# A change to a kernel

A Trainium2 kernel in Tile. Each change is traced through the code before it is run; then its result is given, and at the end why.

## The inputs

From the reference program:

~~~python
D_MODEL = 1024
BATCH = 1
SEQ = 512
DEPTH = 2
N_BRANCH = 4
BRANCH_W = 256
SGU_GROUPS = 4
SGU_GD = BRANCH_W // SGU_GROUPS
SGU_CHUNK = 128
ATT_HEADS = 4
ATT_HD = 64
IDX_HEADS = 8
IDX_HD = 64
TOPK_MAX = 256
QBLOCK = 128
ROPE_THETA = 10000.0
MLSTM_HEADS = 4
MLSTM_HD = 64
MLSTM_CHUNK = 128
CONV_WIDTH = 3
D_FF = 4 * D_MODEL
EPS = 1e-6
SPLIT_SIZES = (
    BRANCH_W, BRANCH_W,
    ATT_HEADS * ATT_HD, ATT_HEADS * ATT_HD, ATT_HEADS * ATT_HD,
    IDX_HEADS * IDX_HD, IDX_HD, IDX_HEADS,
    MLSTM_HEADS * MLSTM_HD, MLSTM_HEADS * MLSTM_HD, MLSTM_HEADS * MLSTM_HD, MLSTM_HEADS * MLSTM_HD,
    MLSTM_HEADS, MLSTM_HEADS,
    BRANCH_W, BRANCH_W, BRANCH_W,
    N_BRANCH * D_MODEL,
)
IN_W = sum(SPLIT_SIZES)
kernel_name = "hybrid_gated_parallel_mixers"
_drawn_inputs = setup_inputs
def setup_inputs(seed: int = 0) -> dict:
    key = jax.random.key(seed)
    ks = jax.random.split(key, 20)
    f32 = jnp.float32
    def nrm(k, shape, scale):
        return jax.random.normal(k, shape, f32) * scale
    def gain(k, shape):
        return 1.0 + 0.02 * jax.random.normal(k, shape, f32)
    f_bias = jnp.linspace(3.0, 6.0, MLSTM_HEADS, dtype=f32)[None, :] + 0.1 * jax.random.normal(ks[11], (DEPTH, MLSTM_HEADS), f32)
    return {
        "x": nrm(ks[0], (BATCH, SEQ, D_MODEL), 1.0),
        "ln_mix": gain(ks[1], (DEPTH, D_MODEL)),
        "w_in": nrm(ks[2], (DEPTH, D_MODEL, IN_W), D_MODEL ** -0.5),
        "sgu_norm": gain(ks[3], (DEPTH, BRANCH_W)),
        "sgu_w": nrm(ks[4], (DEPTH, SGU_GROUPS, SGU_CHUNK, SGU_CHUNK), SGU_CHUNK ** -0.5),
        "sgu_b": gain(ks[5], (DEPTH, SGU_GROUPS, SGU_CHUNK)),
        "q_norm": gain(ks[6], (DEPTH, ATT_HD)),
        "k_norm": gain(ks[7], (DEPTH, ATT_HD)),
        "kidx_norm": gain(ks[8], (DEPTH, IDX_HD)),
        "mlstm_i_bias": nrm(ks[10], (DEPTH, MLSTM_HEADS), 0.1),
        "mlstm_f_bias": f_bias,
        "mlstm_norm": gain(ks[12], (DEPTH, MLSTM_HEADS * MLSTM_HD)),
        "conv_w": nrm(ks[13], (DEPTH, CONV_WIDTH, BRANCH_W), CONV_WIDTH ** -0.5),
        "w_branch": nrm(ks[14], (DEPTH, N_BRANCH, BRANCH_W, D_MODEL), BRANCH_W ** -0.5),
        "w_out": nrm(ks[15], (DEPTH, D_MODEL, D_MODEL), D_MODEL ** -0.5),
        "ln_mlp": gain(ks[16], (DEPTH, D_MODEL)),
        "w_up": nrm(ks[17], (DEPTH, D_MODEL, D_FF), D_MODEL ** -0.5),
        "w_down": nrm(ks[18], (DEPTH, D_FF, D_MODEL), D_FF ** -0.5),
    }
def setup_inputs(seed=0):
    import zlib
    import numpy as np
    out = dict(_drawn_inputs(seed))
    spreads = {}
    factors = {'sgu_norm': 8.0,
     'sgu_b': 6.31,
     'q_norm': 8.0,
     'k_norm': 8.0,
     'kidx_norm': 6.444,
     'mlstm_i_bias': 8.0,
     'mlstm_norm': 7.934}
    for name, (base, spread) in spreads.items():
        noise = np.random.default_rng([zlib.crc32(name.encode()), seed]).standard_normal(out[name].shape)
        drawn = base * np.exp(spread * noise) if base else spread * noise
        out[name] = __import__('jax').numpy.asarray(drawn.astype(out[name].dtype))
    for name, factor in factors.items():
        out[name] = (out[name] * factor).astype(out[name].dtype)
    return out
~~~

## The kernel

This version passes the check below.

~~~python
from contextlib import ExitStack
import numpy as np
import concourse.bass as bass
import concourse.tile as tile
from concourse import mybir
F32 = mybir.dt.float32
F32R = mybir.dt.float32r
BF16 = mybir.dt.bfloat16
AF = mybir.ActivationFunctionType
ALU = mybir.AluOpType
AX = mybir.AxisListType
PSUM = bass.MemoryType.PSUM
P = 128
D = 1024
T = 512
NL = 2
KD = D // P
NC = T // P
FF = 4096
EPS = 1e-6
SENT = -3.4e38
NEG = -3.0e38
NWARM = 10
WB = (2, 3)
BIG = 1e30
COL = dict(a_u=0, a_v=256, b_q=512, b_k=768, b_v=1024, b_qi=1280, b_ki=1792, b_wi=1856,
           c_q=1864, c_k=2120, c_v=2376, c_o=2632, c_i=2888, c_f=2892, d_b=2896,
           d_c=3152, d_x=3408, g=3664)
G1 = list(range(COL["b_qi"], COL["b_qi"] + 512))
G2 = (list(range(COL["b_ki"], COL["b_ki"] + 72)) + list(range(COL["c_i"], COL["c_i"] + 8))
      + list(range(COL["b_q"], COL["b_q"] + 256)))
G3 = list(range(COL["b_k"], COL["b_k"] + 512))
G4 = list(range(COL["c_v"], COL["c_v"] + 512))
G5 = list(range(COL["a_v"], COL["a_v"] + 256))
GATE_ORDER = (0, 3, 2, 1)
def chunk_plan():
    plan = []
    def tok(cols, kk):
        for k in range(0, KD, kk):
            plan.append(("w_in", (k * P, (k + kk) * P), cols))
    def fm(c0):
        plan.append(("w_in", (0, D), list(range(c0, c0 + P))))
    tok(G1, 2)
    tok(G2, 2)
    tok(G3, 2)
    for n in ("c_q", "c_k"):
        fm(COL[n]); fm(COL[n] + P)
    tok(G4, 2)
    tok(G5, 4)
    fm(COL["a_u"]); fm(COL["a_u"] + P)
    for i in range(2):
        for n in ("d_c", "d_x", "d_b"):
            fm(COL[n] + i * P)
    for n in GATE_ORDER:
        for m in range(KD):
            g0 = COL["g"] + n * D + m * P
            plan.append(("gate", n, m, list(range(g0, g0 + P))))
    for m in range(KD):
        plan.append(("w_out", (0, D), list(range(m * P, m * P + P))))
    for hf in range(2):
        for j in range(16):
            f0 = hf * 2048 + j * P
            plan.append(("w_up", (0, D), list(range(f0, f0 + P))))
        for m in range(KD):
            for q in range(2):
                r0 = hf * 2048 + q * D
                plan.append(("w_down", (r0, r0 + D), list(range(m * P, m * P + P))))
    return plan
WCH = 10 * P
def chunk_shape(ch):
    if ch[0] == "gate":
        return 10, P
    return (ch[1][1] - ch[1][0]) // P, len(ch[2])
CO = {}
_o = 0
for _n, _w in (("ident", 128), ("tri", 128), ("negP", 128), ("bigP", 128), ("bigT", 128),
               ("cos", 256), ("sin", 256)):
    CO[_n] = (_o, _o + _w)
    _o += _w
NCONST = _o
LO = {}
_o = 0
for _n, _w in (("ln_mix", 8), ("ln_mlp", 8), ("sgu_norm", 2), ("mlstm_norm", 2), ("conv", 6),
               ("qn", 64), ("qn_s", 64), ("kn", 64), ("kn_s", 64), ("xn", 64), ("xn_s", 64),
               ("ib", 4), ("fb", 4)):
    LO[_n] = (_o, _o + _w)
    _o += _w
NLP = _o
class Paced:
    def __init__(self, tc, eng, at):
        self._tc, self._eng, self._at = tc, eng, at
        self._dep = mybir.DependencyInfo(mybir.DependencyClass.NoSync, mybir.DependencyReason.SCHED_ONLY)
    def __getattr__(self, name):
        f = getattr(self._eng, name)
        def call(*a, **k):
            r = f(*a, **k)
            if self._at["side"] and self._at["mm"] is not None:
                self._tc.add_manual_dep(ins_of(r), ins_of(self._at["mm"]).name, self._dep, reason="pace")
            return r
        return call
def ins_of(r):
    return getattr(r, "ins", r)
def trunk(tc, x_in, wall, consts, lps, sgus, out):
    nc = tc.nc
    at = dict(mm=None, side=False)
    V, S, G, T_ = (Paced(tc, e, at) for e in (nc.vector, nc.scalar, nc.gpsimd, nc.tensor))
    HP = tc.high_priority
    plan = chunk_plan()
    with ExitStack() as es:
        def pool(name, **kw):
            return es.enter_context(tc.tile_pool(name=name, bufs=1, **kw))
        cpool, hpool, wpool = pool("cpool"), pool("hpool"), pool("wpool")
        psum = pool("psum", space=PSUM)
        PSB = dict(mm=4, ms=4)
        def mmtile(name, tag="mm"):
            return psum.tile([P, 512], F32, name=name, tag=tag, bufs=PSB[tag])
        x_dram = [x_in] + [nc.dram_tensor(f"x_{l}_dram", (KD, P, T), F32, kind="Internal").ap()
                           for l in range(1, NL)]
        xs = [None]
        def open_x():
            xs[0] = ExitStack()
            xp = xs[0].enter_context(tc.tile_pool(name="xp", bufs=1, side="right"))
            return [xp.tile([P, T], F32, name=f"x{k}") for k in range(KD)]
        cst = cpool.tile([P, NCONST], F32, name="cst")
        x = open_x()
        lp0 = cpool.tile([P, NLP], F32, name="lp", tag="lp")
        nc.scalar.dma_start(lp0[:, 0:16], lps[0, :, 0:16])
        def load_x0(k):
            if k < 2:
                with HP():
                    nc.sync.dma_start(x[k], x_in[k])
            else:
                nc.sync.dma_start(x[k], x_in[k])
            if k == 1:
                nc.scalar.dma_start(cst, consts)
                nc.scalar.dma_start(lp0[:, 16:], lps[0, :, 16:])
        def co(n):
            return cst[:, CO[n][0]:CO[n][1]]
        ident, tri, bigP, bigT, negP = co("ident"), co("tri"), co("bigP"), co("bigT"), co("negP")
        cosT = co("cos").rearrange("p (c d) -> p c d", d=64)
        sinT = co("sin").rearrange("p (c d) -> p c d", d=64)
        ones = cpool.tile([P, 1], F32, name="ones")
        V.memset(ones, 1.0 / D)
        warm = hpool.tile([P, T], F32, name="warm", tag="acc").bitcast(BF16)[:, 0:T]
        V.memset(warm, 0.0)
        S.activation(warm[:, 0:1], ones, AF.Tanh)
        pw = mmtile("warm")
        for _ in range(NWARM):
            T_.matmul(pw, warm[:, 0:P], warm, start=True, stop=True)
        nhalf = cpool.tile([P, 64], F32, name="nhalf")
        G.memset(nhalf, -0.5)
        def rpow(out_, in_):
            n = in_.shape
            G.tensor_tensor(out_, in_, nhalf[0:n[0], 0:n[1]], ALU.pow)
        off = [0]
        pos = [0]
        def next_w():
            kk, n = chunk_shape(plan[pos[0] % len(plan)])
            pos[0] += 1
            L = kk * n
            raw = wpool.tile([P, WCH], F32, name="raw", tag="raw", bufs=WB[0])
            hi = wpool.tile([P, WCH], F32R, name="whi", tag="whi", bufs=WB[1])
            lo = wpool.tile([P, WCH], F32R, name="wlo", tag="wlo", bufs=WB[1])
            src = wall[off[0]:off[0] + P * L].rearrange("(p l) -> p l", l=L)
            off[0] += P * L
            with HP():
                nc.sync.dma_start(raw[:, :L], src)
                S.copy(hi[:, :L], raw[:, :L])
                V.tensor_sub(lo[:, :L], raw[:, :L], hi[:, :L].bitcast(F32))
            return (hi[:, :L].rearrange("p (k n) -> p k n", n=n),
                    lo[:, :L].rearrange("p (k n) -> p k n", n=n))
        def mm3(o, ah, al, bh, bl, start, stop):
            T_.matmul(o, ah, bh, start=start, stop=False)
            T_.matmul(o, ah, bl, start=False, stop=False)
            r = T_.matmul(o, al, bh, start=False, stop=stop)
            if not at["side"]:
                at["mm"] = r
        def pmm(o, a, b, start=True, stop=True):
            T_.matmul(o, a, b, start=start, stop=stop)
        def ptr(o, i):
            n = i.shape[0]
            T_.transpose(o, i, ident[0:n, 0:n])
        side = []
        def tick():
            at["side"] = True
            for g in list(side):
                if next(g, side) is side:
                    side.remove(g)
            at["side"] = False
        def flush():
            while side:
                tick()
        def fm_group(pt, w_h, w_l, bh, bl, k0=0, n=KD, first=True, last=True):
            for k in range(n):
                mm3(pt, w_h[:, k], w_l[:, k], bh[k0 + k], bl[k0 + k], first and k == 0, last and k == n - 1)
                if k == n // 2 - 1 or k == n - 1:
                    tick()
        def norm(x, gain, hh, hl, load=None):
            acc = hpool.tile([P, T], F32, name="acc", tag="acc")
            for k in range(KD):
                g = gain[:, k:k + 1]
                if load:
                    load(k)
                with HP():
                    S.activation(hh[k], x[k], AF.Identity, scale=g)
                    V.scalar_tensor_tensor(hl[k], x[k], g, hh[k].bitcast(F32), ALU.mult, ALU.subtract)
                    if k == 0:
                        S.activation(acc, x[k], AF.Square)
                    else:
                        sq = hpool.tile([P, T], F32, name="sq", tag="sq", bufs=2)
                        S.activation(sq, x[k], AF.Square)
                        V.tensor_add(acc, acc, sq)
            rs = hpool.tile([P, 4], F32, name="rs", tag="rs")
            t4 = hpool.tile([P, 4], F32, name="t4", tag="t4")
            rb = hpool.tile([P, T], F32, name="rb", tag="rb")
            def gen():
                yield
                yield
                pa = mmtile("pa", "ms")
                for c in range(NC):
                    pmm(pa[:, c:c + 1], acc[:, c * P:(c + 1) * P], ones)
                with HP():
                    V.tensor_scalar(t4, pa[:, 0:4], EPS, None, ALU.add)
                    rpow(rs, t4)
                yield
                pb = mmtile("pb", "ms")
                for c in range(NC):
                    pmm(pb[:, c * P:(c + 1) * P], rs[:, c:c + 1].to_broadcast([P, P]), ident)
                with HP():
                    S.copy(rb, pb)
            side.append(gen())
            return rs, rb
        def htiles():
            return ([hpool.tile([P, T], F32R, name=f"hh{k}", tag=f"hh{k}") for k in range(KD)],
                    [hpool.tile([P, T], F32R, name=f"hl{k}", tag=f"hl{k}") for k in range(KD)])
        for l in range(NL):
            lpt = lp0
            if l > 0:
                lpt = cpool.tile([P, NLP], F32, name="lp", tag="lp")
                nc.scalar.dma_start(lpt, lps[l])
            def lp(n):
                return lpt[:, LO[n][0]:LO[n][1]]
            hh, hl = htiles()
            rs, rb = norm(x, lp("ln_mix"), hh, hl, load_x0 if l == 0 else None)
            xs[0].close()
            with ExitStack() as em:
                x = mixer(tc, em, locals())
            hh, hl = htiles()
            _, rb = norm(x, lp("ln_mlp"), hh, hl)
            with tc.tile_pool(name="ap", bufs=1) as ap:
                for hf in range(2):
                    ah, al = [], []
                    def relu2(j, pt):
                        u = ap.tile([P, T], F32, name="u", tag="u", bufs=2)
                        a = ap.tile([P, T], F32, name="a", tag="a", bufs=2)
                        ah.append(ap.tile([P, T], F32R, name=f"ah{j}", tag=f"ah{j}"))
                        al.append(ap.tile([P, T], F32R, name=f"al{j}", tag=f"al{j}"))
                        with HP():
                            V.scalar_tensor_tensor(u, pt, 0.0, rb, ALU.max, ALU.mult)
                            S.activation(a, u, AF.Square)
                            S.copy(ah[j], a)
                            V.tensor_sub(al[j], a, ah[j].bitcast(F32))
                    for j in range(16):
                        w_h, w_l = next_w()
                        pt = mmtile("up")
                        fm_group(pt, w_h, w_l, hh, hl)
                        if hf == 0 and j == 0:
                            first = pt
                            continue
                        if hf == 0 and j == 1:
                            relu2(0, first)
                        relu2(j, pt)
                    for m in range(KD):
                        pt = mmtile("dn")
                        for q in range(2):
                            w_h, w_l = next_w()
                            fm_group(pt, w_h, w_l, ah, al, q * 8, 8, q == 0, q == 1)
                        with HP():
                            V.tensor_add(x[m], x[m], pt)
                            if hf == 1:
                                nc.sync.dma_start(out[m] if l == NL - 1 else x_dram[l + 1][m], x[m])
        xs[0].close()
def mixer(tc, em, env):
    nc = tc.nc
    HP = tc.high_priority
    (V, S, G, T_, l, mmtile, next_w, mm3, pmm, ptr, side, tick, flush, fm_group, rpow, lp, hh, hl, rs, rb, ident, tri, bigP, bigT, negP, cosT, sinT,
     sgus, open_x, x_dram) = (
        env[n] for n in ("V", "S", "G", "T_", "l", "mmtile", "next_w", "mm3", "pmm", "ptr", "side", "tick", "flush", "fm_group", "rpow", "lp", "hh", "hl", "rs", "rb",
                         "ident", "tri", "bigP", "bigT", "negP", "cosT", "sinT", "sgus",
                         "open_x", "x_dram"))
    yp = em.enter_context(tc.tile_pool(name="yp", bufs=1))
    def et(name):
        return yp.tile([P, T], F32, name=name, tag="e", bufs=8)
    def ytile(n):
        return (yp.tile([P, 2, T], F32R, name=f"yh{n}", tag="yh", bufs=3),
                yp.tile([P, 2, T], F32R, name=f"yl{n}", tag="yl", bufs=3))
    tscope = ExitStack()
    tp = tscope.enter_context(tc.tile_pool(name="tp", bufs=1))
    def tt(shape, name, bufs=1, tag=None):
        return tp.tile(shape, F32, name=name, tag=tag or name, bufs=bufs)
    def half(h):
        return slice((h % 2) * 64, (h % 2) * 64 + 64)
    def blk(c):
        return slice(c * P, (c + 1) * P)
    def wait(n):
        for _ in range(n):
            yield
    def tok_proj(n, kk, chunks, tags):
        pts = {c: mmtile("tk", tags[i]) for i, c in enumerate(chunks)}
        for k0 in range(0, KD, kk):
            w_h, w_l = next_w()
            for c in chunks:
                for k in range(kk):
                    mm3(pts[c][:, :n], hh[k0 + k][:, blk(c)], hl[k0 + k][:, blk(c)], w_h[:, k], w_l[:, k],
                        k0 + k == 0, k0 + k == KD - 1)
                if c % 2 == 1:
                    tick()
        return pts
    def fm_proj():
        w_h, w_l = next_w()
        pt = mmtile("fm")
        fm_group(pt, w_h, w_l, hh, hl)
        return pt
    def split_ps(hi, lo, src):
        S.copy(hi, src)
        V.tensor_sub(lo, src, hi.bitcast(F32))
    def hv(t):
        return t.rearrange("p (h d) -> p h d", d=64)
    def rot(out_, src, cos, sin, t, hi=False):
        def go():
            V.tensor_mul(out_, src, cos)
            V.tensor_mul(t[:, :, 0:32], src[:, :, 32:64], sin[:, :, 0:32])
            V.tensor_mul(t[:, :, 32:64], src[:, :, 0:32], sin[:, :, 32:64])
        if hi:
            with HP():
                go()
        else:
            go()
        V.tensor_add(out_, out_, t)
    MM4 = ["mm"] * 4
    MS4 = ["ms"] * 4
    pq = tok_proj(512, 2, [1, 2, 3], MM4)
    qr = {}
    for c in (1, 2, 3):
        qr[c], t = et(f"qr{c}"), et("qt")
        rot(hv(qr[c]), hv(pq[c]), cosT[:, c:c + 1].to_broadcast([P, 8, 64]),
            sinT[:, c:c + 1].to_broadcast([P, 8, 64]), hv(t), hi=True)
    psm = tok_proj(336, 2, range(4), MS4)
    sm = tt([P, 4, 80], "sm")
    qe = [et("qe0"), et("qe1")]
    for c in range(4):
        with HP():
            S.activation(sm[:, c], psm[c][:, 0:80], AF.Identity, scale=rs[:, c:c + 1])
            S.activation(qe[c // 2][:, (c % 2) * 256:(c % 2) * 256 + 256], psm[c][:, 80:336], AF.Identity,
                         scale=rs[:, c:c + 1])
    rsh = tt([P, 4], "rsh")
    V.tensor_scalar(rsh, rs, 0.5, None, ALU.mult)
    def table(n):
        t = et("tab")
        tv = t.rearrange("p (i c d) -> p i c d", i=2, d=64)
        G.tensor_tensor(tv[:, 0], cosT, lp(n + "n").unsqueeze(1).to_broadcast([P, 4, 64]), ALU.mult)
        G.tensor_tensor(tv[:, 1], sinT, lp(n + "n_s").unsqueeze(1).to_broadcast([P, 4, 64]), ALU.mult)
        return tv[:, 0], tv[:, 1]
    wx = tt([P, 4, 8], "wx")
    V.scalar_tensor_tensor(wx, sm[:, :, 64:72], 0.125 * 8 ** -0.5, rs.unsqueeze(2).to_broadcast([P, 4, 8]),
                           ALU.mult, ALU.mult)
    qiT = {}
    def rtile(name):
        return tp.tile([P, T], F32R, name=name, tag="ix", bufs=8)
    kiT = rtile("kiH"), rtile("kiL")
    def indexer_prep():
        ct, st = table("x")
        ki = sm[:, :, 0:64]
        mu = tt([P, 4], "mu")
        va = tt([P, 4], "va")
        V.tensor_reduce(mu, ki, AX.X, ALU.add)
        V.tensor_scalar(mu, mu, 1.0 / 64, None, ALU.mult)
        V.tensor_sub(ki, ki, mu.unsqueeze(2).to_broadcast([P, 4, 64]))
        t = et("kt1")
        t1, t2 = hv(t[:, 0:256]), hv(t[:, 256:512])
        V.tensor_mul(t1, ki, ki)
        V.tensor_reduce(va, t1, AX.X, ALU.add)
        V.tensor_scalar(va, va, 1.0 / 64, EPS, ALU.mult, ALU.add)
        rpow(va, va)
        rot(t1, ki, ct, st, t2)
        kid = et("kid")
        V.tensor_mul(kid.rearrange("p (c r d) -> p c r d", r=2, d=64),
                     t1.unsqueeze(2).to_broadcast([P, 4, 2, 64]),
                     va.unsqueeze(2).unsqueeze(3).to_broadcast([P, 4, 2, 64]))
        for c in (1, 2, 3):
            pk = mmtile("qiT", "ms")
            for j in range(4):
                ptr(pk[:, blk(j)], qr[c][:, blk(j)])
            qiT[c] = rtile("qiH"), rtile("qiL")
            split_ps(*qiT[c], pk)
            yield
        yield
        pk = mmtile("kiT", "ms")
        for c in range(4):
            ptr(pk[:, blk(c)], kid[:, blk(c)])
        split_ps(*kiT, pk)
        yield from wait(3)
    def indexer(b, sco):
        W = (b + 1) * P
        for h in range(8):
            pt = mmtile("ix", "ms")
            mm3(pt[:, :W], qiT[b][0][half(h), blk(h // 2)], qiT[b][1][half(h), blk(h // 2)],
                kiT[0][half(h), :W], kiT[1][half(h), :W], True, True)
            rel = tt([P, T], "rel", 3, "X")
            S.activation(rel[:, :W], pt[:, :W], AF.Relu)
            w = wx[:, b, h:h + 1]
            if h == 0:
                V.tensor_scalar(sco[:, :b * P], rel[:, :b * P], w, 0.0, ALU.mult, ALU.add)
                V.scalar_tensor_tensor(sco[:, b * P:], rel[:, b * P:W], w, negP, ALU.mult, ALU.add)
            else:
                V.scalar_tensor_tensor(sco, rel[:, :W], w, sco, ALU.mult, ALU.add)
            if h % 2 == 1:
                yield
    def top(sco, per):
        m8 = tt([P, 8], "m8", 3)
        for r in range(16):
            V.max(m8, sco)
            V.match_replace(sco, m8, sco, SENT)
            if r % per == per - 1:
                yield
        V.tensor_scalar(sco, sco, SENT, BIG, ALU.not_equal, ALU.mult)
    def attention(sel, yb):
        yt, Ls, pTs = {}, {}, {}
        def softmax(b, h):
            W = (b + 1) * P
            pt = mmtile("lg", "ms")
            j = h // 2
            mm3(pt[:, :W], qkT[0][half(h), j, blk(b)], qkT[1][half(h), j, blk(b)],
                qkT[0][half(h), 2 + j, :W], qkT[1][half(h), 2 + j, :W], True, True)
            L = rtile("L").bitcast(F32)
            mn = tt([P, 1], "mn", 2)
            se = tt([P, 1], "se", 4)
            V.tensor_tensor_reduce(L[:, :W], pt[:, :W], sel[b], 1.0, 3.4e38, ALU.add, ALU.min, mn)
            S.activation(L[:, :W], L[:, :W], AF.Exp, bias=mn, scale=-1.0, accum_out=se)
            V.reciprocal(se, se)
            Ls[b, h] = (L, se)
        def transp(b, h):
            W = (b + 1) * P
            pk = mmtile("pT", "ms")
            for s in range(b + 1):
                ptr(pk[:, blk(s)], Ls[b, h][0][:, blk(s)])
            pT = rtile("pT").bitcast(F32)
            S.copy(pT[:, :W], pk[:, :W])
            pTs[b, h] = pT
        def values(b, h):
            if h == 0:
                yt[b] = tt([P, 4, 64], "yt", 2)
            po = mmtile("av", "ms")
            for s in range(b + 1):
                pmm(po[:, 0:64], pTs[b, h][:, blk(s)], vt[:, s, h * 64:(h + 1) * 64], s == 0, s == b)
            V.tensor_scalar(yt[b][:, h], po[:, 0:64], Ls[b, h][1], None, ALU.mult)
        def out(b):
            pk = mmtile("yT", "ms")
            y2 = yt[b].rearrange("p h d -> p (h d)")
            for j in range(2):
                ptr(pk[:, blk(j)], y2[:, blk(j)])
            pv = pk[:, 0:256].rearrange("p (j t) -> p j t", j=2)
            yh, yl = yb[0][:, :, blk(b)], yb[1][:, :, blk(b)]
            S.copy(yh, pv)
            V.tensor_sub(yl, pv, yh.bitcast(F32))
        seq = [(b, h) for b in range(4) for h in range(4)]
        for i in range(len(seq) + 3):
            if i >= 3 and seq[i - 3][1] == 3:
                out(seq[i - 3][0])
            if 2 <= i < len(seq) + 2:
                values(*seq[i - 2])
            if 1 <= i < len(seq) + 1:
                transp(*seq[i - 1])
            if i < len(seq):
                softmax(*seq[i])
            yield
    lfs = []
    def forget_gates():
        s16 = [P, 4, 4]
        ip, fp, th, zz, z2, pl, lf, gc = (tt(s16, "c_" + n) for n in ("ip", "fp", "th", "zz", "z2", "pl", "lf", "gc"))
        V.tensor_add(ip, sm[:, :, 72:76], lp("ib").unsqueeze(1).to_broadcast(s16))
        V.tensor_add(fp, sm[:, :, 76:80], lp("fb").unsqueeze(1).to_broadcast(s16))
        S.activation(th, fp, AF.Tanh, scale=0.5)
        V.scalar_tensor_tensor(th, th, -1.0, th, ALU.mult, ALU.max)
        V.tensor_scalar(zz, th, 3.0, None, ALU.add)
        V.reciprocal(zz, zz)
        V.tensor_scalar(th, th, -1.0, 1.0, ALU.mult, ALU.add)
        V.tensor_mul(zz, zz, th)
        V.tensor_mul(z2, zz, zz)
        V.tensor_scalar(pl, z2, 1.0 / 17, None, ALU.mult)
        for d in (15, 13, 11, 9, 7, 5, 3):
            V.scalar_tensor_tensor(pl, pl, 1.0 / d, z2, ALU.add, ALU.mult)
        V.scalar_tensor_tensor(pl, pl, 1.0, zz, ALU.add, ALU.mult)
        V.tensor_scalar(fp, fp, 0.0, None, ALU.min)
        V.scalar_tensor_tensor(lf, pl, -2.0, fp, ALU.mult, ALU.add)
        lfs.extend((ip, lf, gc))
        yield
    def mlstm(yc):
        def finish(c, h2):
            pk = mmtile("hT", "ms")
            mn = lp("mlstm_norm")
            for j in range(2):
                ptr(pk[:, blk(j)], h2[:, blk(j)])
            for j in range(2):
                yh, yl = yc[0][:, j, blk(c)], yc[1][:, j, blk(c)]
                S.activation(yh, pk[:, blk(j)], AF.Identity, scale=mn[:, j:j + 1])
                V.scalar_tensor_tensor(yl, pk[:, blk(j)], mn[:, j:j + 1], yh.bitcast(F32), ALU.mult, ALU.subtract)
        ip, lf, gc = lfs
        pb = mmtile("bc", "ms")
        pmm(pb[:, 0:16], tri, lf.rearrange("p c h -> p (c h)"))
        V.tensor_sub(gc, ip, pb[:, 0:16].rearrange("p (c h) -> p c h", h=4))
        mst = tt([4, 5], "mst")
        V.memset(mst, 0.0)
        rows = {}
        def row_part(c):
            pr = mmtile("br", "ms")
            pmm(pr[0:4, 0:P], lf[:, c], tri)
            ptr(pr[0:4, P:2 * P], ip[:, c])
            br, gr, Gr, R = tt([4, P], "br"), tt([4, P], "gr"), tt([4, P], "Gr", 2), tt([4, 3, P], "R", 2)
            V.tensor_copy(br, pr[0:4, 0:P])
            V.tensor_sub(gr, pr[0:4, P:2 * P], br)
            V.tensor_tensor_scan(Gr, gr, gr, mst[:, c:c + 1], ALU.max, ALU.max)
            V.tensor_add(mst[:, c + 1:c + 2], br[:, P - 1:P], Gr[:, P - 1:P])
            V.tensor_scalar(R[:, 0], Gr, -1.0, mst[:, c:c + 1], ALU.mult, ALU.add)
            V.tensor_scalar(R[:, 1], gr, Gr[:, P - 1:P], None, ALU.subtract)
            V.scalar_tensor_tensor(R[:, 2], br, -1.0, Gr, ALU.mult, ALU.subtract)
            rows[c] = (Gr, R)
        yield
        row_part(0)
        yield from wait(4)
        Cp = None
        prev = None
        for c in range(4):
            Gr, R = rows[c]
            pe_ = mmtile("cols", "ms")
            for i in range(3):
                ptr(pe_[:, i * 4:i * 4 + 4], R[:, i])
            for h in range(4):
                pmm(pe_[half(h), 12 + h // 2:13 + h // 2], ident[0:4, h:h + 1].to_broadcast([4, 64]),
                    R[:, 0, P - 1:P])
            E3 = tt([P, 14], "E3", 2)
            S.activation(E3, pe_[:, 0:14], AF.Exp)
            pg = mmtile("Gb", "ms")
            for h in range(4):
                pmm(pg[:, blk(h)], ident[0:4, h:h + 1].to_broadcast([4, P]), Gr)
            X = tt([P, 4, P], "X", 3)
            for h in range(4):
                V.scalar_tensor_tensor(X[:, h], pg[:, blk(h)], gc[:, c, h:h + 1], bigT, ALU.subtract, ALU.max)
            S.activation(X, X, AF.Exp, scale=-1.0)
            yield from wait(2)
            for r in range(2):
                pS = mmtile("S", "ms")
                for i in range(2):
                    pmm(pS[:, blk(i)], ckT[half(r), i, blk(c)], cqT[half(r), i, blk(c)])
                V.tensor_mul(X[:, r::2], X[:, r::2], pS[:, 0:256].rearrange("p (h j) -> p h j", h=2))
            nd = tt([P, 4, 65], "nd", 2)
            if c > 0:
                for r in range(2):
                    pi = mmtile("inter", "ms")
                    for i in range(2):
                        pmm(pi[:, i * 65:(i + 1) * 65], cqT[half(r), i, blk(c)], Cp[half(r), i])
                    V.tensor_mul(nd[:, r::2], pi[:, 0:130].rearrange("p (h d) -> p h d", h=2),
                                 E3[:, r:4:2].unsqueeze(2).to_broadcast([P, 2, 65]))
            if c < 3:
                pk = mmtile("ktok", "ms")
                for j in range(2):
                    ptr(pk[:, blk(j)], ckT[:, j, blk(c)])
                kw = tt([P, 4, 64], "kw", 2, "kh")
                V.tensor_mul(kw, hv(pk[:, 0:256]), E3[:, 4:8].unsqueeze(2).to_broadcast([P, 4, 64]))
                row_part(c + 1)
            yield from wait(3)
            if prev is not None:
                finish(*prev)
            pn = mmtile("intra", "ms")
            for h in range(4):
                pmm(pn[:, h * 65:(h + 1) * 65], X[:, h], vaug[:, c, h])
            pnv = pn[:, 0:260].rearrange("p (h d) -> p h d", h=4)
            if c > 0:
                V.tensor_add(nd, nd, pnv)
            else:
                V.tensor_copy(nd, pnv)
            if c < 3:
                pu = mmtile("U", "ms")
                for h in range(4):
                    pmm(pu[half(h), (h // 2) * 65:(h // 2) * 65 + 65], kw[:, h], vaug[:, c, h])
                Cn = tt([P, 2, 65], "Cn", 2)
                if c == 0:
                    V.tensor_copy(Cn, pu[:, 0:130].rearrange("p (i d) -> p i d", i=2))
                else:
                    for i in range(2):
                        V.scalar_tensor_tensor(Cn[:, i], Cp[:, i], E3[:, 12 + i:13 + i],
                                               pu[:, i * 65:(i + 1) * 65], ALU.mult, ALU.add)
                Cp = Cn
            dn = tt([P, 4], "dn", 2)
            dv = nd[:, :, 64]
            V.scalar_tensor_tensor(dn, dv, -1.0, dv, ALU.mult, ALU.max)
            V.tensor_tensor(dn, dn, E3[:, 8:12], ALU.max)
            V.reciprocal(dn, dn)
            hc = tt([P, 4, 64], "hc", 2, "kh")
            V.tensor_mul(hc, nd[:, :, 0:64], dn.unsqueeze(2).to_broadcast([P, 4, 64]))
            S.activation(nd[:, :, 0:64], hc, AF.Square)
            V.tensor_reduce(dn, nd[:, :, 0:64], AX.X, ALU.add)
            V.tensor_scalar(dn, dn, 1.0 / 64, EPS, ALU.mult, ALU.add)
            rpow(dn, dn)
            V.tensor_scalar(dn, dn, 0.5, None, ALU.mult)
            V.tensor_mul(hc, hc, dn.unsqueeze(2).to_broadcast([P, 4, 64]))
            h2 = hc.rearrange("p h d -> p (h d)")
            V.scalar_tensor_tensor(h2, to[:, c], 1.0, h2, ALU.add, ALU.mult)
            prev = (c, h2)
            yield from wait(2)
        yield from wait(2)
        finish(*prev)
    sel = {0: bigP}
    def select():
        yield from indexer_prep()
        for b in (1, 2, 3):
            sel[b] = tt([P, (b + 1) * P], f"sco{b}")
            yield from indexer(b, sel[b])
            if b == 1:
                side.append(tops())
    def tops():
        for b, per in ((1, 2), (2, 1), (3, 1)):
            yield from top(sel[b], per)
    qkT = tp.tile([P, 4, T], F32R, name="qkH"), tp.tile([P, 4, T], F32R, name="qkL")
    def qk_prep(i, n, src):
        ssq = tt([P, 16], "ssq", 2)
        ct, st = table(n)
        for c2 in range(2):
            t = et("sqh")
            S.activation(t, src[c2], AF.Square)
            V.tensor_reduce(ssq[:, c2 * 8:c2 * 8 + 8], hv(t), AX.X, ALU.add)
        V.tensor_scalar(ssq, ssq, 1.0 / 64, EPS, ALU.mult, ALU.add)
        rpow(ssq, ssq)
        if i == 0:
            V.tensor_scalar(ssq, ssq, -0.125, None, ALU.mult)
        rots = []
        for c2 in range(2):
            r_, t = et("rr"), et("rt")
            for j in range(2):
                c = c2 * 2 + j
                s_ = slice(j * 256, j * 256 + 256)
                rot(hv(r_[:, s_]), hv(src[c2][:, s_]), ct[:, c:c + 1].to_broadcast([P, 4, 64]),
                    st[:, c:c + 1].to_broadcast([P, 4, 64]), hv(t[:, s_]))
            V.tensor_mul(hv(r_), hv(r_), ssq[:, c2 * 8:c2 * 8 + 8].unsqueeze(2).to_broadcast([P, 8, 64]))
            rots.append(r_)
        for _ in range(5):
            yield
        for c2, r_ in enumerate(rots):
            yield
            pk = mmtile("qkT", "ms")
            for j in range(4):
                ptr(pk[:, blk(j)], r_[:, blk(j)])
            for j in range(2):
                c = c2 * 2 + j
                o = (slice(None), slice(2 * i, 2 * i + 2), blk(c))
                split_ps(qkT[0][o], qkT[1][o], pk[:, j * 256:j * 256 + 256].rearrange("p (j t) -> p j t", j=2))
    side.append(forget_gates())
    side.append(select())
    side.append(qk_prep(0, "q", qe))
    kvp = tok_proj(512, 2, range(4), MM4)
    ke = [et("ke0"), et("ke1")]
    vt = tt([P, 4, 256], "vt")
    for c in range(4):
        with HP():
            S.activation(ke[c // 2][:, (c % 2) * 256:(c % 2) * 256 + 256], kvp[c][:, 0:256], AF.Identity,
                         scale=rs[:, c:c + 1])
            S.activation(vt[:, c], kvp[c][:, 256:512], AF.Identity, scale=rs[:, c:c + 1])
    side.append(qk_prep(1, "k", ke))
    cqT = tt([P, 2, T], "cqT")
    ckT = tt([P, 2, T], "ckT")
    for i in range(2):
        pt = fm_proj()
        with HP():
            V.tensor_mul(cqT[:, i], pt, rb)
    for i in range(2):
        pt = fm_proj()
        with HP():
            V.scalar_tensor_tensor(ckT[:, i], pt, 0.125, rb, ALU.mult, ALU.mult)
    pvo = tok_proj(512, 2, range(4), MM4)
    vaug = tt([P, 4, 4, 65], "vaug")
    to = tt([P, 4, 256], "to")
    G.memset(vaug[:, :, :, 64:65], 1.0)
    for c in range(4):
        with HP():
            S.activation(vaug[:, c, :, 0:64], hv(pvo[c][:, 0:256]), AF.Identity, scale=rs[:, c:c + 1])
            S.activation(to[:, c], pvo[c][:, 256:512], AF.Tanh, scale=rsh[:, c:c + 1])
    yc = ytile(2)
    side.append(mlstm(yc))
    def gelu2(v, sq):
        S.activation(sq, v, AF.Square)
        V.tensor_scalar(sq, sq, 0.044715, 1.0, ALU.mult, ALU.add)
        V.tensor_mul(sq, sq, v)
        S.activation(sq, sq, AF.Tanh, scale=float(np.sqrt(2 / np.pi)))
        V.scalar_tensor_tensor(v, sq, 1.0, v, ALU.add, ALU.mult)
    ya = ytile(0)
    pav = tok_proj(256, 4, range(4), MM4)
    v2 = [et("v20"), et("v21")]
    for c in range(4):
        with HP():
            S.activation(v2[c // 2][:, (c % 2) * 256:(c % 2) * 256 + 256], pav[c][:, :256], AF.Identity,
                         scale=rs[:, c:c + 1])
    vs = tt([P, 4], "vs")
    for c2 in range(2):
        t = et("gv")
        gelu2(v2[c2], t)
        for j in range(2):
            s_ = slice(j * 256, j * 256 + 256)
            c = c2 * 2 + j
            S.activation(t[:, s_], v2[c2][:, s_], AF.Square, accum_out=vs[:, c:c + 1])
    V.tensor_scalar(vs, vs, 1.0 / 1024, EPS, ALU.mult, ALU.add)
    rpow(vs, vs)
    for c in range(4):
        s_ = slice((c % 2) * 256, (c % 2) * 256 + 256)
        V.tensor_scalar(v2[c // 2][:, s_], v2[c // 2][:, s_], vs[:, c:c + 1], 0.5, ALU.mult, ALU.mult)
    wt = et("wt")
    bb = et("bb")
    nc.scalar.dma_start(wt, sgus[l, :, 0:512])
    nc.scalar.dma_start(bb[:, 0:256], sgus[l, :, 512:768])
    wtv = wt.rearrange("p (g t) -> p g t", g=4)
    G.tensor_tensor(wtv, wtv, tri.unsqueeze(1).to_broadcast([P, 4, P]), ALU.mult)
    gn = tt([P, 2], "gn")
    G.tensor_scalar(bb[:, 0:256], bb[:, 0:256], 0.5, None, ALU.mult)
    G.tensor_scalar(gn, lp("sgu_norm"), 0.5, None, ALU.mult)
    def sgu_mix(i, u2, t):
        yield
        pt = mmtile("mix", "ms")
        for c in range(4):
            for j in range(2):
                g = 2 * i + j
                o = (c % 2) * 256 + g * 64
                pmm(pt[half(j), blk(c)], v2[c // 2][:, o:o + 64], wtv[:, g])
        V.scalar_tensor_tensor(t.rearrange("p (c t) -> p c t", c=4), pt.rearrange("p (c t) -> p c t", c=4),
                               gn[:, i:i + 1], bb[:, i * P:i * P + P].unsqueeze(1).to_broadcast([P, 4, P]),
                               ALU.mult, ALU.add)
        V.tensor_mul(t, t, u2)
        S.copy(ya[0][:, i], t)
        V.tensor_sub(ya[1][:, i], t, ya[0][:, i].bitcast(F32))
    for i in range(2):
        pt = fm_proj()
        u2, t = et("u2"), et("gu")
        with HP():
            V.tensor_mul(u2, pt, rb)
        gelu2(u2, t)
        side.append(sgu_mix(i, u2, t))
    yd = ytile(3)
    cw = lp("conv")
    for i in range(2):
        dc, z, db, t = et("dc"), et("z"), et("db"), et("cv")
        for j, dst in enumerate((dc, z, db)):
            pt = fm_proj()
            with HP():
                V.tensor_mul(dst, pt, rb)
        V.tensor_mul(z, z, dc)
        V.tensor_scalar(t, z, cw[:, 4 + i:5 + i], None, ALU.mult)
        V.scalar_tensor_tensor(t[:, 1:], z[:, :T - 1], cw[:, 2 + i:3 + i], t[:, 1:], ALU.mult, ALU.add)
        V.scalar_tensor_tensor(t[:, 2:], z[:, :T - 2], cw[:, i:1 + i], t[:, 2:], ALU.mult, ALU.add)
        V.tensor_mul(t, t, db)
        S.copy(yd[0][:, i], t)
        V.tensor_sub(yd[1][:, i], t, yd[0][:, i].bitcast(F32))
    merged = []
    def gates(n, y, gi, last=None):
        yh, yl = y
        for m in range(KD):
            w_h, w_l = next_w()
            pg = mmtile("g")
            fm_group(pg, w_h, w_l, hh, hl)
            pp = mmtile("p")
            for k in range(2):
                mm3(pp, w_h[:, KD + k], w_l[:, KD + k], yh[:, k], yl[:, k], k == 0, k == 1)
            gs = yp.tile([P, T], F32, name="gs", tag="gs", bufs=2)
            if gi == 0:
                merged.append(et(f"mg{m}"))
            with HP():
                V.tensor_mul(gs, pg, rb)
                S.activation(gs, gs, AF.Tanh, scale=0.5)
                if gi == 0:
                    V.scalar_tensor_tensor(merged[m], gs, 1.0, pp, ALU.add, ALU.mult)
                else:
                    V.scalar_tensor_tensor(gs, gs, 1.0, pp, ALU.add, ALU.mult)
                    V.tensor_add(merged[m], merged[m], gs)
                if last:
                    mh, ml = last
                    S.activation(mh[m], merged[m], AF.Copy, scale=0.5)
                    V.scalar_tensor_tensor(ml[m], merged[m], 0.5, mh[m].bitcast(F32), ALU.mult, ALU.subtract)
    gates(0, ya, 0)
    yb = ytile(1)
    side.append(attention(sel, yb))
    gates(3, yd, 1)
    gates(2, yc, 2)
    flush()
    tscope.close()
    x = open_x()
    for k in range(KD):
        nc.sync.dma_start(x[k], x_dram[l][k])
    mp = em.enter_context(tc.tile_pool(name="mp", bufs=1))
    mh = [mp.tile([P, T], F32R, name=f"mh{m}") for m in range(KD)]
    ml = [mp.tile([P, T], F32R, name=f"ml{m}") for m in range(KD)]
    gates(1, yb, 3, (mh, ml))
    for m in range(KD):
        w_h, w_l = next_w()
        pt = mmtile("wo")
        for k in range(KD):
            mm3(pt, w_h[:, k], w_l[:, k], mh[k], ml[k], k == 0, k == KD - 1)
        with HP():
            V.tensor_add(x[m], x[m], pt)
    return x
def _consts():
    c = np.zeros((P, NCONST), np.float32)
    i = np.arange(P)
    def put(n, a):
        c[:, CO[n][0]:CO[n][1]] = a
    put("ident", np.eye(P))
    tri = i[:, None] <= i[None, :]
    put("tri", tri)
    put("negP", np.where(tri.T, 0.0, NEG))
    put("bigP", np.where(tri.T, 0.0, BIG))
    put("bigT", np.where(tri, 0.0, BIG))
    inv = np.float32(10000.0) ** (-np.arange(32, dtype=np.float32) * np.float32(2.0) / np.float32(64))
    ang = (np.arange(T, dtype=np.float32)[:, None] * inv[None, :].astype(np.float32)).astype(np.float32)
    co, si = np.cos(ang).astype(np.float32), np.sin(ang).astype(np.float32)
    cos = np.concatenate([co, co], 1).reshape(NC, P, 64).transpose(1, 0, 2)
    sin = np.concatenate([-si, si], 1).reshape(NC, P, 64).transpose(1, 0, 2)
    put("cos", cos.reshape(P, 256))
    put("sin", sin.reshape(P, 256))
    return c
def _pack(inp):
    a = {n: np.asarray(v) for n, v in inp.items()}
    plan = chunk_plan()
    parts = []
    for l in range(NL):
        for ch in plan:
            if ch[0] == "gate":
                _, n, m, cols = ch
                b = np.concatenate([a["w_in"][l][:, cols], a["w_branch"][l, n][:, m * P:(m + 1) * P]], 0)
            else:
                mat, (r0, r1), cols = ch
                b = a[mat][l][r0:r1][:, cols]
            parts.append(b.reshape(b.shape[0] // P, P, -1).transpose(1, 0, 2).reshape(-1))
    wall = np.concatenate(parts)
    lps = np.zeros((NL, P, NLP), np.float32)
    sgus = np.zeros((NL, P, 768), np.float32)
    def bc(v):
        return np.broadcast_to(v[None, :], (P, v.shape[0]))
    def sw(v):
        return np.concatenate([v[32:], v[:32]])
    for l in range(NL):
        def put(n, v):
            lps[l, :, LO[n][0]:LO[n][1]] = v
        put("ln_mix", a["ln_mix"][l].reshape(8, P).T)
        put("ln_mlp", a["ln_mlp"][l].reshape(8, P).T)
        put("sgu_norm", a["sgu_norm"][l].reshape(2, P).T)
        put("mlstm_norm", a["mlstm_norm"][l].reshape(2, P).T)
        put("conv", a["conv_w"][l].reshape(6, P).T)
        for n, s in (("qn", "q_norm"), ("kn", "k_norm"), ("xn", "kidx_norm")):
            put(n, bc(a[s][l]))
            put(n + "_s", bc(sw(a[s][l])))
        put("ib", bc(a["mlstm_i_bias"][l]))
        put("fb", bc(a["mlstm_f_bias"][l]))
        b = a["sgu_b"][l].reshape(2, 2, 1, P)
        b = np.broadcast_to(b, (2, 2, 64, P)).transpose(1, 2, 0, 3).reshape(P, 256)
        sgus[l, :, 0:512] = a["sgu_w"][l].transpose(2, 0, 1).reshape(P, 512)
        sgus[l, :, 512:768] = b
    xT = np.ascontiguousarray(a["x"].reshape(T, KD, P).transpose(1, 2, 0))
    return dict(x=xT, wall=wall, consts=_consts(), lps=lps, sgus=sgus)
def kernel(**inputs):
    import concourse.bacc as _bacc
    import concourse.tile as _tile
    from concourse import mybir as _mybir
    from concourse.bass_utils import run_bass_kernel_spmd as _run
    nc = _bacc.Bacc("TRN2", target_bir_lowering=False, num_devices=1)
    packed = _pack(inputs)
    arrays, args = {}, []
    for name in ("x", "wall", "consts", "lps", "sgus"):
        arr = np.ascontiguousarray(packed[name])
        arrays[f"in_{name}_dram"] = arr
        args.append(nc.dram_tensor(f"in_{name}_dram", arr.shape, _mybir.dt.from_np(arr.dtype),
                                   kind="ExternalInput").ap())
    args.append(nc.dram_tensor("out_0_dram", (KD, P, T), F32, kind="ExternalOutput").ap())
    with _tile.TileContext(nc) as tc:
        trunk(tc, *args)
    r = _run(nc, [arrays], core_ids=[0])
    o = np.asarray(r.results[0]["out_0_dram"])
    return np.ascontiguousarray(o.reshape(D, T).T).reshape(1, T, D)
~~~

## The check

Each version is built for the chip and then run in the instruction-level simulator with its race detector on. The run must end, and the outputs must be finite and agree with the reference within bounds. A version can fail by a data race, a semaphore race, a deadlock, NaN or inf, wrong values, a read of memory that it has not written, or a refusal by the build. The simulator fills memory that was never written with NaN and refuses most reads of bytes that still belong to an earlier tile. Tile gives a tile its slot at its first write; tiles of one tag take their slots in the order in which the code first writes them, while other ready work may be reordered; a deadlock over slots is found when the kernel is built.

## Change 1, to the kernel above

~~~diff
--- before.py
+++ after.py
@@ -22,6 +22,7 @@
 NEG = -3.0e38
 NWARM = 10
 WB = (2, 3)
+G1K = (1, 1, 2, 2, 2)
 BIG = 1e30
 COL = dict(a_u=0, a_v=256, b_q=512, b_k=768, b_v=1024, b_qi=1280, b_ki=1792, b_wi=1856,
            c_q=1864, c_k=2120, c_v=2376, c_o=2632, c_i=2888, c_f=2892, d_b=2896,
@@ -36,11 +37,12 @@
 def chunk_plan():
     plan = []
     def tok(cols, kk):
-        for k in range(0, KD, kk):
+        kks = kk if isinstance(kk, tuple) else (kk,) * (KD // kk)
+        for k, kk in zip(np.cumsum((0,) + kks), kks):
             plan.append(("w_in", (k * P, (k + kk) * P), cols))
     def fm(c0):
         plan.append(("w_in", (0, D), list(range(c0, c0 + P))))
-    tok(G1, 2)
+    tok(G1, G1K)
     tok(G2, 2)
     tok(G3, 2)
     for n in ("c_q", "c_k"):
@@ -122,18 +124,11 @@
             xp = xs[0].enter_context(tc.tile_pool(name="xp", bufs=1, side="right"))
             return [xp.tile([P, T], F32, name=f"x{k}") for k in range(KD)]
         cst = cpool.tile([P, NCONST], F32, name="cst")
-        x = open_x()
         lp0 = cpool.tile([P, NLP], F32, name="lp", tag="lp")
         nc.scalar.dma_start(lp0[:, 0:16], lps[0, :, 0:16])
-        def load_x0(k):
-            if k < 2:
-                with HP():
-                    nc.sync.dma_start(x[k], x_in[k])
-            else:
-                nc.sync.dma_start(x[k], x_in[k])
-            if k == 1:
-                nc.scalar.dma_start(cst, consts)
-                nc.scalar.dma_start(lp0[:, 16:], lps[0, :, 16:])
+        def load_consts():
+            nc.sync.dma_start(cst, consts)
+            nc.sync.dma_start(lp0[:, 16:], lps[0, :, 16:])
         def co(n):
             return cst[:, CO[n][0]:CO[n][1]]
         ident, tri, bigP, bigT, negP = co("ident"), co("tri"), co("bigP"), co("bigT"), co("negP")
@@ -154,11 +149,12 @@
             G.tensor_tensor(out_, in_, nhalf[0:n[0], 0:n[1]], ALU.pow)
         off = [0]
         pos = [0]
-        def next_w():
+        def next_w(raw=None):
             kk, n = chunk_shape(plan[pos[0] % len(plan)])
             pos[0] += 1
             L = kk * n
-            raw = wpool.tile([P, WCH], F32, name="raw", tag="raw", bufs=WB[0])
+            if raw is None:
+                raw = wpool.tile([P, WCH], F32, name="raw", tag="raw", bufs=WB[0])
             hi = wpool.tile([P, WCH], F32R, name="whi", tag="whi", bufs=WB[1])
             lo = wpool.tile([P, WCH], F32R, name="wlo", tag="wlo", bufs=WB[1])
             src = wall[off[0]:off[0] + P * L].rearrange("(p l) -> p l", l=L)
@@ -195,21 +191,23 @@
                 mm3(pt, w_h[:, k], w_l[:, k], bh[k0 + k], bl[k0 + k], first and k == 0, last and k == n - 1)
                 if k == n // 2 - 1 or k == n - 1:
                     tick()
-        def norm(x, gain, hh, hl, load=None):
-            acc = hpool.tile([P, T], F32, name="acc", tag="acc")
-            for k in range(KD):
+        def norm(x, gain, hh, hl, ks=range(KD), acc=None, sq_hp=True):
+            if acc is None:
+                acc = hpool.tile([P, T], F32, name="acc", tag="acc")
+            for k in ks:
                 g = gain[:, k:k + 1]
-                if load:
-                    load(k)
                 with HP():
                     S.activation(hh[k], x[k], AF.Identity, scale=g)
                     V.scalar_tensor_tensor(hl[k], x[k], g, hh[k].bitcast(F32), ALU.mult, ALU.subtract)
+                with HP(None if sq_hp else 0):
                     if k == 0:
                         S.activation(acc, x[k], AF.Square)
                     else:
                         sq = hpool.tile([P, T], F32, name="sq", tag="sq", bufs=2)
                         S.activation(sq, x[k], AF.Square)
                         V.tensor_add(acc, acc, sq)
+            return acc
+        def rstd(acc):
             rs = hpool.tile([P, 4], F32, name="rs", tag="rs")
             t4 = hpool.tile([P, 4], F32, name="t4", tag="t4")
             rb = hpool.tile([P, T], F32, name="rb", tag="rb")
@@ -241,12 +239,13 @@
             def lp(n):
                 return lpt[:, LO[n][0]:LO[n][1]]
             hh, hl = htiles()
-            rs, rb = norm(x, lp("ln_mix"), hh, hl, load_x0 if l == 0 else None)
-            xs[0].close()
+            if l > 0:
+                rs, rb = rstd(norm(x, lp("ln_mix"), hh, hl))
+                xs[0].close()
             with ExitStack() as em:
                 x = mixer(tc, em, locals())
             hh, hl = htiles()
-            _, rb = norm(x, lp("ln_mlp"), hh, hl)
+            _, rb = rstd(norm(x, lp("ln_mlp"), hh, hl))
             with tc.tile_pool(name="ap", bufs=1) as ap:
                 for hf in range(2):
                     ah, al = [], []
@@ -271,21 +270,24 @@
                             relu2(0, first)
                         relu2(j, pt)
                     for m in range(KD):
-                        pt = mmtile("dn")
-                        for q in range(2):
-                            w_h, w_l = next_w()
-                            fm_group(pt, w_h, w_l, ah, al, q * 8, 8, q == 0, q == 1)
-                        with HP():
-                            V.tensor_add(x[m], x[m], pt)
-                            if hf == 1:
-                                nc.sync.dma_start(out[m] if l == NL - 1 else x_dram[l + 1][m], x[m])
+                        end = l == NL - 1 and hf == 1 and m == KD - 1
+                        ws = [next_w() for q in range(2)]
+                        for ts in ((slice(0, 256), slice(256, T)) if end else (slice(0, T),)):
+                            pt = mmtile("dn")[:, ts]
+                            for q, (w_h, w_l) in enumerate(ws):
+                                fm_group(pt, w_h, w_l, [a[:, ts] for a in ah], [a[:, ts] for a in al],
+                                         q * 8, 8, q == 0, q == 1)
+                            with HP():
+                                V.tensor_add(x[m][:, ts], x[m][:, ts], pt)
+                                if hf == 1:
+                                    nc.sync.dma_start((out if l == NL - 1 else x_dram[l + 1])[m][:, ts], x[m][:, ts])
         xs[0].close()
 def mixer(tc, em, env):
     nc = tc.nc
     HP = tc.high_priority
-    (V, S, G, T_, l, mmtile, next_w, mm3, pmm, ptr, side, tick, flush, fm_group, rpow, lp, hh, hl, rs, rb, ident, tri, bigP, bigT, negP, cosT, sinT,
+    (V, S, G, T_, norm, rstd, load_consts, x_in, l, mmtile, next_w, mm3, pmm, ptr, side, tick, flush, fm_group, rpow, lp, hh, hl, ident, tri, bigP, bigT, negP, cosT, sinT,
      sgus, open_x, x_dram) = (
-        env[n] for n in ("V", "S", "G", "T_", "l", "mmtile", "next_w", "mm3", "pmm", "ptr", "side", "tick", "flush", "fm_group", "rpow", "lp", "hh", "hl", "rs", "rb",
+        env[n] for n in ("V", "S", "G", "T_", "norm", "rstd", "load_consts", "x_in", "l", "mmtile", "next_w", "mm3", "pmm", "ptr", "side", "tick", "flush", "fm_group", "rpow", "lp", "hh", "hl",
                          "ident", "tri", "bigP", "bigT", "negP", "cosT", "sinT", "sgus",
                          "open_x", "x_dram"))
     yp = em.enter_context(tc.tile_pool(name="yp", bufs=1))
@@ -298,6 +300,10 @@
     tp = tscope.enter_context(tc.tile_pool(name="tp", bufs=1))
     def tt(shape, name, bufs=1, tag=None):
         return tp.tile(shape, F32, name=name, tag=tag or name, bufs=bufs)
+    if l > 0:
+        rs, rb = env["rs"], env["rb"]
+    def rtile(name):
+        return tp.tile([P, T], F32R, name=name, tag="ix", bufs=8)
     def half(h):
         return slice((h % 2) * 64, (h % 2) * 64 + 64)
     def blk(c):
@@ -305,10 +311,11 @@
     def wait(n):
         for _ in range(n):
             yield
-    def tok_proj(n, kk, chunks, tags):
+    def tok_proj(n, kk, chunks, tags, before=None):
         pts = {c: mmtile("tk", tags[i]) for i, c in enumerate(chunks)}
-        for k0 in range(0, KD, kk):
-            w_h, w_l = next_w()
+        kks = kk if isinstance(kk, tuple) else (kk,) * (KD // kk)
+        for k0, kk in zip(np.cumsum((0,) + kks), kks):
+            w_h, w_l = next_w(before(k0) if before else None)
             for c in chunks:
                 for k in range(kk):
                     mm3(pts[c][:, :n], hh[k0 + k][:, blk(c)], hl[k0 + k][:, blk(c)], w_h[:, k], w_l[:, k],
@@ -339,13 +346,27 @@
         V.tensor_add(out_, out_, t)
     MM4 = ["mm"] * 4
     MS4 = ["ms"] * 4
-    pq = tok_proj(512, 2, [1, 2, 3], MM4)
+    if l > 0:
+        pq = tok_proj(512, G1K, [1, 2, 3], MM4)
+    else:
+        x0, acc = [], []
+        def first_loads(k0):
+            ks = {0: (0, 1), 1: ()}.get(k0, (k0, k0 + 1))
+            for k in ks:
+                x0.append(rtile("x0").bitcast(F32))
+                with HP():
+                    nc.sync.dma_start(x0[k], x_in[k])
+                acc[:] = [norm(x0, lp("ln_mix"), hh, hl, (k,), *acc, sq_hp=False)]
+            return et("raw0") if k0 < 2 else None
+        pq = tok_proj(512, G1K, [1, 2, 3], MM4, first_loads)
+        load_consts()
+        rs, rb = rstd(acc[0])
     qr = {}
     for c in (1, 2, 3):
         qr[c], t = et(f"qr{c}"), et("qt")
         rot(hv(qr[c]), hv(pq[c]), cosT[:, c:c + 1].to_broadcast([P, 8, 64]),
             sinT[:, c:c + 1].to_broadcast([P, 8, 64]), hv(t), hi=True)
-    psm = tok_proj(336, 2, range(4), MS4)
+    psm = tok_proj(336, 2, range(4), ["mm", "ms", "ms", "ms"])
     sm = tt([P, 4, 80], "sm")
     qe = [et("qe0"), et("qe1")]
     for c in range(4):
@@ -365,8 +386,6 @@
     V.scalar_tensor_tensor(wx, sm[:, :, 64:72], 0.125 * 8 ** -0.5, rs.unsqueeze(2).to_broadcast([P, 4, 8]),
                            ALU.mult, ALU.mult)
     qiT = {}
-    def rtile(name):
-        return tp.tile([P, T], F32R, name=name, tag="ix", bufs=8)
     kiT = rtile("kiH"), rtile("kiL")
     def indexer_prep():
         ct, st = table("x")
@@ -722,7 +741,7 @@
     G.tensor_scalar(bb[:, 0:256], bb[:, 0:256], 0.5, None, ALU.mult)
     G.tensor_scalar(gn, lp("sgu_norm"), 0.5, None, ALU.mult)
     def sgu_mix(i, u2, t):
-        yield
+        yield from wait(2)
         pt = mmtile("mix", "ms")
         for c in range(4):
             for j in range(2):
~~~

### Trace

1. Hunks in order.
 - `G1K = (1, 1, 2, 2, 2)` and `tok`: the G1 weights become five chunks. Touches `wall` offsets.
 - `open_x()` and `load_x0` go. `load_consts` puts `cst` and `lp0[:, 16:]` on `nc.sync`.
 - `next_w(raw=None)` takes a foreign raw tile.
 - `norm` gains `ks`, `acc`, `sq_hp`. Its tail becomes `rstd`.
 - Trunk: the norm for l = 0 moves into the mixer, and `xs[0].close()` runs only for l > 0.
 - Down projection: both `next_w` come first, and the very last tile is done in two halves.
 - Mixer: new env names, `rtile` moved up, `tok_proj` with tuples and `before`, `first_loads` (tags "ix", "e"), `psm` tags `["mm","ms","ms","ms"]`.
 - `sgu_mix` waits two ticks.

2. Does the packed stream still match the reader? `np.cumsum((0,) + kks)` for G1K is 0,1,2,4,6,8. The zip with five sizes gives k0 = 0,1,2,4,6 with kk = 1,1,2,2,2, so rows 0:128, 128:256, 256:512, 512:768 and 768:1024. `_pack` reshapes with `b.shape[0] // P` per chunk, and `next_w` takes L = 512 or 1024 from `chunk_shape` of the same plan. For kk = 2 the cumsum is 0,2,4,6,8 and the zip stops after four. For G5, kk = 4 gives 0,4. Both sides use the same order, so offsets agree.

3. The starts are now numpy integers, so `start` is `k0 + k == 0` as a numpy bool, and `x_in[k]` is indexed by one for k ≥ 2. The values are right. How the builder takes such types is not in the printed lines, so this stays a small refusal risk, as does the argument in `HP(None if sq_hp else 0)`.

4. Who writes `hh[k]` before pq reads it in layer 0? `first_loads(0)` handles k = 0 and 1, `first_loads(1)` handles none, 2 handles 2,3, 4 handles 4,5, and 6 handles 6,7. `before(k0)` runs ahead of that chunk's `mm3`. The middle trip k0 = 2 reads `hh[2]`, `hh[3]`, written just before. `lp("ln_mix")` is columns 0:8, loaded by the scalar DMA of `lp0[:, 0:16]`. All eight norms are complete before `rstd(acc[0])`.

5. Is the accumulator carried? On the first call `*acc` is empty, so `norm` makes a tile in tag "acc" (shared with `warm`, whose last readers are the ten warm matmuls) and writes it with Square at k = 0. Later calls pass the same tile and add. `sq` has two slots, each released by its add. Lower priority changes when the adds run, not the tracked dependencies on `acc`.

6. Slots in "ix" (8): the eight x0 tiles fill it exactly. Next come `kiT` and `qiH`, whose first writes are in `indexer_prep`. Each x0 is released by its Identity, subtract and Square, none of which needs anything later. No cycle arises. Tag "e": two `raw0` tiles of 512 fp32 hold L = 512 exactly, then qr/qt three times make 8. `qe0` and `qe1` take the slots freed by the raw splits. The pools do not grow.

7. Is `cst` read before it is written? In layer 0 pq uses only `hh`, `hl` and weights, and the warm matmuls use `warm`. The first readers are `pb` (`ident`) and `rot` (`cosT`), both traced after `load_consts()`. Its DMAs wait on nothing the mixer must produce. At most a few prefetched weight loads precede them, and those block only on slots whose matmuls are free to run. `lp0[:, 16:]` is first read by `table`, later still.

8. When do `rs` and `rb` exist in layer 0? The generator now enters `side` after pq. psm has four chunks with ticks at c = 1 and c = 3, so eight ticks: tick 1 and 2 are bare yields, tick 3 emits `pa` and `rs`, tick 4 emits `pb` and `rb`. `S.activation(sm..., scale=rs...)` follows tick 8. `rb` is first read at cqT. For l > 0, pq has ten ticks, with `env["rs"]` set by the trunk.

9. PSUM slots there: "ms" holds psm[1..3] after the first chunk, then `pa` is fourth. `pb` is fifth: can it block for ever? `pa` frees once `t4` has read it, which needs only the four `pa` matmuls. Even were `pb` to take a psm slot, psm's evacuation needs `rs` and not `rb`, and no psm matmul depends on `pb`. The old MS4 list would have left `pa` without a slot while psm waited for `rs`; the "mm" entry avoids that. "mm": `warm` plus three pq is four. psm[0] takes the slot released by `warm` or by a `rot`. kvp's four wait on `rot` and on the `rs` copies, all earlier on the tensor stream's dependency order.

10. `sgu_mix` with `wait(2)`: "e" can hold v20, v21, wt, bb, u2, gu, u2, gu, which is all 8 slots. `dc` then needs one. Mix 0 is appended before the i = 1 `fm_proj`, whose two ticks use both yields. The first tick of the dc `fm_proj` emits mix 0, ahead of the dc write, freeing its u2 and gu. Mix 1 gets dc's two ticks as yields and runs on z's first tick, before z is written. So dc takes the first freed slot and z the second; db and cv follow after mix 1 frees v20, v21, wt, bb and its own pair. `ya` is complete before `gates(0, ya, 0)`. This margin is tight, but it closes.

11. Residual path: `x_dram[0]` is `x_in`, so the reload after `tscope.close()` supplies layer 0. `open_x()` there sets `xs[0]` before any `close`: the l = 1 close and the final one. `rtile`, `et`, `lp` and `load_consts` are all bound before use, and `locals()` contains the new names.

12. Down projection: two weight pairs live of three whi/wlo slots, and matmuls of the earlier m free the oldest. At the end, two separate "dn" tiles take columns 0:256 and 256:512 in different banks. Each group has its own first matmul, since `q == 0` and k == 0. The Trainium skill's PSUM page says a first matmul clears bits over its whole bank, which is harmless with a bank each. Adds and stores use the same `ts`, so out is covered once.

13. Operands: Identity, Square and the subtract take SBUF fp32 views of x0, legal on ScalarE and VectorE. The DMAs copy fp32 to fp32 on the sync queue, so no cast is involved, and the skill's DMA page requires GpSimd only for casts.

14. Weighing: no ordering, slot or coverage fault followed. The riskiest new access is the `dc` write into full tag "e", closed by mix 0 being emitted on dc's first tick. Next is `pb` in "ms", closed by `pa`'s early release. What remains is builder treatment of numpy scalars and the `HP` argument. The forecast is that it passes.

Verdict before the run: it passes the check (chance of passing: 77 in 100).

### Result

The version passed the check.

## Why change 1 passed

A near version deadlocked:

~~~text
DeadlockException: Deadlock detected!
Tile lp_6489 (needed by I-6490, InstDMACopy from kernel.py::238) is waiting for a slot of tag 'lp' (without tag= or offset=, a tile's tag is its name) of pool 'cpool' (bufs=1); all of that tag's slots are held by lp_68.
Tile pa_345 (needed by I-346, InstMatmult from kernel.py::98) is waiting for a slot of tag 'ms' of pool 'psum' (bufs=4); all of that tag's slots are held by tk_293, tk_294, tk_295, tk_296.
Tile fm_742 (needed by I-743, InstMatmult from kernel.py::98) is waiting for a slot of tag 'mm' of pool 'psum' (bufs=4); all of that tag's slots are held by tk_449, tk_450, tk_451, tk_452.
[cut]
~~~

From that version to this one:

~~~diff
--- before.py
+++ after.py
@@ -271,12 +271,15 @@
                         relu2(j, pt)
                     for m in range(KD):
-                        pt = mmtile("dn")
-                        for q in range(2):
-                            w_h, w_l = next_w()
-                            fm_group(pt, w_h, w_l, ah, al, q * 8, 8, q == 0, q == 1)
-                        with HP():
-                            V.tensor_add(x[m], x[m], pt)
-                            if hf == 1:
-                                nc.sync.dma_start(out[m] if l == NL - 1 else x_dram[l + 1][m], x[m])
+                        end = l == NL - 1 and hf == 1 and m == KD - 1
+                        ws = [next_w() for q in range(2)]
+                        for ts in ((slice(0, 256), slice(256, T)) if end else (slice(0, T),)):
+                            pt = mmtile("dn")[:, ts]
+                            for q, (w_h, w_l) in enumerate(ws):
+                                fm_group(pt, w_h, w_l, [a[:, ts] for a in ah], [a[:, ts] for a in al],
+                                         q * 8, 8, q == 0, q == 1)
+                            with HP():
+                                V.tensor_add(x[m][:, ts], x[m][:, ts], pt)
+                                if hf == 1:
+                                    nc.sync.dma_start((out if l == NL - 1 else x_dram[l + 1])[m][:, ts], x[m][:, ts])
         xs[0].close()
 def mixer(tc, em, env):
@@ -364,5 +367,5 @@
         rot(hv(qr[c]), hv(pq[c]), cosT[:, c:c + 1].to_broadcast([P, 8, 64]),
             sinT[:, c:c + 1].to_broadcast([P, 8, 64]), hv(t), hi=True)
-    psm = tok_proj(336, 2, range(4), MS4)
+    psm = tok_proj(336, 2, range(4), ["mm", "ms", "ms", "ms"])
     sm = tt([P, 4, 80], "sm")
     qe = [et("qe0"), et("qe1")]
@@ -739,5 +742,5 @@
     G.tensor_scalar(gn, lp("sgu_norm"), 0.5, None, ALU.mult)
     def sgu_mix(i, u2, t):
-        yield
+        yield from wait(2)
         pt = mmtile("mix", "ms")
         for c in range(4):
~~~

The place most at risk is the tail of layer 0's norm, now `rstd`, which the change moves behind pq. `rstd` now enters `side` only after `tok_proj(512, G1K, ...)`, so `pa` and `pb` are written during psm's ticks, while psm's four tiles are open. Those tiles are evacuated by `S.activation(..., scale=rs[:, c:c + 1])`, which needs `rs`, which needs `pa`.

The line that keeps it right is `["mm", "ms", "ms", "ms"]`: psm holds three of the four "ms" slots, so `pa` takes the fourth, is read into `t4`, and frees it for `pb`.

In the near version that line is `MM4`'s sibling `MS4`, and the message says so: `pa_345` waits on 'ms', "all of that tag's slots are held by tk_293, tk_294, tk_295, tk_296". Those four release only after `rs`, so the wait is a cycle. The `fm_742` and `lp_6489` waits are likely consequences: kvp's copies also scale by `rs`, and layer 0's `lp` cannot be released.

The deciding rule, that a tile gets a slot at its first write and a full tag makes it wait, comes from the check's text and the message. In the kernel before the change `norm` appended its generator ahead of pq, whose eight ticks emitted `pa` and `pb` before psm was written.

On a chip. No chip run of this version is shown, and a pass in the simulator leaves that open.

The trace in hindsight. Step 9 decided it: it names the cycle that `MS4` would make and the entry that removes it, and the near run shows that cycle. Step 8's ticks recount correctly: four chunks with two ticks each, `pa` on the third and `pb` on the fourth. Step 4's mapping of `first_loads` is right, and its "All eight norms are complete" holds in the sense of traced. Step 7 is false in "`lp0[:, 16:]` is first read by `table`": `forget_gates` is appended to `side` ahead of `select` and `qk_prep`, so `lp("ib")` and `lp("fb")` are read first. Those reads are traced after `load_consts()` too, so the step's conclusion stands. Step 13 is too narrow in "only for casts": the DMA page ties accumulating DMAs to GpSimd as well, but no DMA here accumulates. Step 3 left numpy scalars and `HP(None if sq_hp else 0)` to unseen builder behaviour; the pass settles both for the build. Step 10's tight "e" slots also built without a deadlock.

To carry over. When a generator that produces a scale is moved behind a projection whose PSUM tiles are evacuated with that scale, count the tag's slots those tiles hold and check that one remains for the generator's own tile.
